# Adaptive-normalised block with a chunked state-space path and multi-window causal pooling

A Trainium2 kernel in raw Bass, and a series of changes to it. Each change is traced through the code, then its result is given.

The kernel streams weight blocks into two `raw` slots; the scalar engine splits off a high part (`split_hi`), the vector engine the remainder (`split_lo`), and the tensor engine multiplies with both. Four turns each handle two channel blocks: `in_weights`, `tables` and `out_weights` build state-space coefficients, `rotate_in` and `rotate_out` run the scan, and `pooling` forms windowed means less `pu` that `pool_high` and `pooling` split into `pool_hi` and `pool_lo`. Buffers of this phase sit from `a_at` upward in bytes that later phases reuse as `in_hi`, `y_raw` and `in_raw`, and `vt` is a view of `pa`. The sync engine issues the loads, the round trips through DRAM and the stores. Every order between engines, and between dependent vector instructions, comes from explicit semaphore counts.

## The inputs

The reference program's inputs, by name, type and shape:

~~~text
x: float32 [1, 1024, 1024]
c: float32 [1, 1024]
w_ada: float32 [1, 1024, 3072]
b_ada: float32 [1, 3072]
norm_pre: float32 [1, 1024]
norm_post: float32 [1, 1024]
w_in: float32 [1, 1024, 6144]
pool_w: float32 [1, 4, 256, 256]
pool_scale: float32 [1, 1024]
ssm_a_re: float32 [1, 64, 64]
ssm_a_im: float32 [1, 64, 64]
ssm_log_dt: float32 [1, 64]
ssm_b_re: float32 [1, 64, 64, 16]
ssm_b_im: float32 [1, 64, 64, 16]
ssm_c_re: float32 [1, 64, 16, 64]
ssm_c_im: float32 [1, 64, 16, 64]
ssm_d: float32 [1, 64, 16]
glu_w: float32 [1, 1024, 1024]
glu_b: float32 [1, 1024]
w_branch_pool: float32 [1, 1024, 1024]
w_branch_ssm: float32 [1, 1024, 1024]
w_out: float32 [1, 1024, 1024]
~~~

## The kernel

This version passes the check below. Parts that the changes do not touch are left out, as marked.

~~~python
from contextlib import ExitStack
import concourse.bass as bass
from concourse import mybir
from concourse.alu_op_type import AluOpType as ALU
ACT = mybir.ActivationFunctionType
F32 = mybir.dt.float32
F32R = mybir.dt.float32r
I32 = mybir.dt.int32
P = 128
D = 1024
KT = D // P
SEQ = 1024
CH = 8
NC = SEQ // CH
HALF = 512
G = 64
SG = 16
NS = 64
GB = P // SG
WINDOWS = (2, 4, 8, 16)
LEVELS = 4
PAD = WINDOWS[-1]
EPS = 1e-6
CF = 80
IO = 32
TILE = 4096
J_G = 0
J_P, W_P = J_G + 5, 5
J_F1, W_F1 = J_P + 4 * 8, W_P + 4 * 6
J_BP, W_BP = J_F1 + 1, W_F1 + 1
J_GLU, W_GLU = J_BP + 4 * 4, W_BP + 4 * 6
J_F3, W_F3 = J_GLU + 4 * 4, W_GLU + 4 * 4
J_BS, W_BS = J_F3 + 2, W_F3 + 2
J_OUT, W_ALL = J_BS + 4 * 2, W_BS + 4 * 2
ACT_HIGH = (0, 2, 4, 6)
# ... lines 36 to 45 left out
    def __init__(self, eng, sem):
        self.eng, self.sem, self.base, self.k, self.turn, self.per = eng, sem, 0, 0, None, 0
    def did(self, ins):
        ins.then_inc(self.sem, 1)
        self.k += 1
    def landed(self):
        v = self.base + self.k
        self.eng.wait_ge(self.sem, v if self.turn is None else self.turn * self.per + v)
    def do(self, ins):
        self.did(ins)
        self.landed()
    def loop(self, turn, per):
        self.base, self.k, self.turn, self.per = self.base + self.k, 0, turn, per
    def end(self, turns):
        assert self.k == self.per, (self.k, self.per)
        self.base, self.k, self.turn = self.base + self.per * turns, 0, None
def build(nc, x, c_d, cols_d, consts_d, a_re_d, a_im_d, log_dt_d, bc_d, w_ada_d, wstream_d, pool_d, w_out_d, out):
    ctx = ExitStack()
    with ctx:
        def sem(name):
            return ctx.enter_context(nc.semaphore(name))
        def psum(name):
            return ctx.enter_context(nc.psum_tensor(name, [P, 2 * HALF], F32))
        cur = [-(-nc.sbuf_base // 64) * 64]
        def at(name, shape, offset, dt=F32):
            return nc.alloc_sbuf_tensor_at(name, shape, dt, offset=offset)
        def nbytes(shape):
            n = 4
            for s in shape[1:]:
                n *= s
            return -(-n // 32) * 32
        def new(name, shape, dt=F32):
            t = at(name, shape, cur[0], dt)
            cur[0] += nbytes(shape)
            return t
# ... lines 81 to 87 left out
        raw_at = cur[0]
        raw = [new(f"raw{s}", [P, KT, P]) for s in range(2)]
        diag = at("diag", [P, CH, P], cur[0] + 3 * TILE)
        w_hi = [new(f"w_hi{s}", [P, KT, P], F32R) for s in range(2)]
        w_lo = [new(f"w_lo{s}", [P, KT, P], F32R) for s in range(2)]
        squares = at("squares", [P, SEQ], raw_at)
        gt = [new(f"gt{s}", [P, SEQ]) for s in range(2)]
        rt = [new(f"rt{s}", [P, SEQ]) for s in range(2)]
        a_at = cur[0]
        b_at, c_at = a_at + 8 * TILE, a_at + 16 * TILE
        cur[0] = a_at + 24 * TILE
        x_tok = at("x_tok", big, a_at)
        coef = at("coef", [P, G, CF], c_at)
        mod_out = at("mod_out", [P, 2, D], c_at + 6 * TILE)
        in_hi = at("in_hi", big, a_at, F32R)
        in_raw = at("in_raw", big, c_at)
        y_raw = at("y_raw", big, b_at)
        in_lo = at("in_lo", big, c_at, F32R)
        ys_raw = at("ys_raw", big, b_at)
        ys_lo = at("ys_lo", big, b_at, F32R)
        wo_raw = at("wo_raw", [P, KT, D], c_at)
        wo_lo = at("wo_lo", [P, KT, D], c_at, F32R)
        wo_hi_big = at("wo_hi", [P, KT, D], a_at, F32R)
        wo_hi_first = [at(f"wo_hi{n}", [P, D], raw_at + o * TILE, F32R) for n, o in enumerate((2, 4, 1))]
        wo_hi = [t[:, :] for t in wo_hi_first] + [wo_hi_big[:, n, :] for n in range(3, KT)]
        p1 = [a_at]
        def ssm(name, shape, dt=F32):
            t = at(name, shape, p1[0], dt)
            p1[0] += nbytes(shape)
            return t
        cf = ssm("cf", [P, GB, IO])
        bc = ssm("bc", [P, 5, GB, SG])
        v = ssm("v", [P, GB, CH, SG])
        wout = ssm("wout", [P, GB, CH, SG])
        cc = ssm("cc", [P, GB, SG])
        win = ssm("win", [P, GB, P])
        ks = ssm("ks", [P, GB, SG])
        dk = ssm("dk", [P, GB, SG])
        toep = ssm("toep", [P, CH, GB, SG])
        taps = ssm("taps", [P, GB, CH, SG])
        u_in = ssm("u_in", [P, GB, NC])
        u_out = ssm("u_out", [P, SEQ])
        st = ssm("st", [P, GB, NC])
        sw = ssm("sw", [P, GB, NC])
        sq = ssm("sq", [P, GB, NC])
        y_act = ssm("y_act", [P, GB, NC])
        cos_t = [ssm(f"cos_t{s}", [P, GB, NC]) for s in range(2)]
        sin_t = [ssm(f"sin_t{s}", [P, GB, NC]) for s in range(2)]
        cfp = ssm("cfp", [P, GB, CF - IO])
        pad = [P, PAD + SEQ]
        pu, pa, pb = ssm("pu", pad), ssm("pa", pad), ssm("pb", pad)
        pfix = ssm("pfix", [P, 2, CH])
        vt = pa[:, PAD:].rearrange("p (g t h) -> p g t h", t=CH, h=SG)
        cos_p, sin_p = st, sw
        pool_hi = ssm("pool_hi", [P, 2, SEQ], F32R)
        pool_lo = ssm("pool_lo", [P, 2, SEQ], F32R)
        assert p1[0] <= cur[0], (p1[0], cur[0])
        cols = new("cols", [P, 56])
        consts = new("consts", [P, 232])
        mod_acc = new("mod_acc", [P, 2 * KT])
        g_col = new("g_col", [P, KT])
        s_col = new("s_col", [P, KT])
        gate_col = new("gate_col", [P, KT])
        glub = new("glub", [P, KT])
        r8 = new("r8", [P, KT, GB])
        stat = new("stat", [P, 6, 8])
        ones = at("ones", [P, P], cur[0])
        pw_raw = new("pw_raw", [P, 4, P])
        gate_row = at("gate_row", [P, D], cur[0])
        silu_row = at("silu_row", [P, D], cur[0])
        pw_hi = new("pw_hi", [P, 4, P], F32R)
        pw_lo = new("pw_lo", [P, 4, P], F32R)
        assert cur[0] <= nc.sbuf_usable_end, cur[0]
        npre, b_ada = cols[:, 0:8], cols[:, 8:32]
        npost, pscale, glu_b = cols[:, 32:40], cols[:, 40:48], cols[:, 48:56]
        ident = consts[:, 0:128]
        sign = consts[:, 128:129]
        inv_n = consts[:, 149:213].rearrange("p (g t c) -> p g t c", t=CH, c=2)
        dmask = consts[:, 213:229]
        ps = [psum("ps0"), psum("ps1")]
        psa = psum("psa")
        psb = psum("psb")
        xt = [psa, psb, ps[1]]
        def scratch(name, shape):
            return nc.dram_tensor(name, shape, F32).ap()
        coef_d = scratch("coef_d", [KT, P, GB * CF])
        k_d = scratch("k_d", [KT, P, GB * SG])
        u_d = scratch("u_d", [KT, P, SEQ])
# ... lines 176 to 194 left out
        dve_step, pool_step = sem("dve_step"), sem("pool_step")
        coef_ready, coef_stored, coef_in = sem("coef_ready"), sem("coef_stored"), sem("coef_in")
        pads_ready = sem("pads_ready")
        v_ready, tables_ready, wout_ready = sem("v_ready"), sem("tables_ready"), sem("wout_ready")
        cfp_in, tables_in = sem("cfp_in"), sem("tables_in")
        a_done, win_ready, k_taken, k_ready = sem("a_done"), sem("win_ready"), sem("k_taken"), sem("k_ready")
# ... lines 201 to 204 left out
        y_done, y_taken, y_stored = sem("y_done"), sem("y_taken"), sem("y_stored")
        pooled, pool_hi_done, pool_lo_done = sem("pooled"), sem("pool_hi_done"), sem("pool_lo_done")
        yp_stored = [sem("yp_stored0"), sem("yp_stored1")]
        gs_stored = [sem("gs_stored0"), sem("gs_stored1")]
# ... lines 209 to 219 left out
        def by_residue(z):
            return z[:, PAD:].rearrange("p (c t) -> p t c", t=CH)
        def half(base, per, i, k):
            return (base + k) // 2 + (per // 2) * i
# ... lines 224 to 234 left out
        MAGIC = 12582912.0
# ... lines 236 to 271 left out
        def rounded(steps, out_, in_, scale):
            steps.do(nc.vector.tensor_scalar(out_, in_, scale, MAGIC, ALU.mult, ALU.add))
            steps.do(nc.vector.tensor_scalar(out_, out_, MAGIC, None, ALU.subtract))
        def exp(steps, out_, in_, width):
            do = steps.do
            tt, stt, ts = nc.vector.tensor_tensor, nc.vector.scalar_tensor_tensor, nc.vector.tensor_scalar
            k, r, p, q = (wide[z][:, 0:width] for z in ("k", "r", "p", "q"))
            do(ts(q, in_, -87.0, 88.0, ALU.max, ALU.min))
            rounded(steps, k, q, 1.4426950408889634)
            do(stt(r, k, -0.693359375, q, ALU.mult, ALU.add))
# ... lines 282 to 290 left out
        def plain_angles(steps):
            do, tt, ts = steps.do, nc.vector.tensor_tensor, nc.vector.tensor_scalar
            exp(steps, par["dt"], par["ldt"], G)
            do(tt(wide["ang"][:, 0:G], par["aim"], par["dt"], ALU.mult))
            do(ts(wide["ang"][:, G:], wide["ang"][:, 0:G], float(CH), None, ALU.mult))
        def magnitudes(steps):
            do, tt, ts = steps.do, nc.vector.tensor_tensor, nc.vector.tensor_scalar
            do(ts(par["are"], par["are"], -1e-4, None, ALU.min))
            do(tt(wide["arg"][:, 0:G], par["are"], par["dt"], ALU.mult))
            do(ts(wide["arg"][:, G:], wide["arg"][:, 0:G], float(CH), None, ALU.mult))
# ... lines 301 to 370 left out
            def power(dst, src, by, n):
                wideb = lambda a: a[:, :, by:by + 1].broadcast_to((P, G, n))
                cmul(pr[:, :, dst:dst + n], pi[:, :, dst:dst + n], pr[:, :, src:src + n], pi[:, :, src:src + n],
                     wideb(pr), wideb(pi), tmp_a[:, :, 0:n], tmp_b[:, :, 0:n])
# ... lines 375 to 403 left out
        def store_out(sp, t):
            parts = [slice(0, HALF), slice(HALF, D)] if t == CH - 1 else [slice(0, D)]
            for n, part in enumerate(parts):
                sp.wait_ge(o_ready, t + 1 + n)
                sp.dma_start(o_view[t][:, part], gt[t % 2][:, part]).then_inc(out_stored[t % 2], 16)
        @block.sync
        def _(sp):
# ... lines 411 to 416 left out
            def load_w(w, before, slot, kt=KT):
                if before is not None:
                    sp.wait_ge(raw_free[slot], before)
                sp.dma_start(raw[slot][:, 0:kt, :], wstream_d[w][:, 0:kt, :]).then_inc(raw_in[slot], 16)
            def load_cf(b):
                sp.dma_start(cf[:, :, :], coef_d[b].rearrange("p (g f) -> p g f", f=CF)[:, :, 0:IO]).then_inc(coef_in, 16)
            def load_cfp(b):
                for q in range(2):
                    half_p = slice(NS * q, NS * q + NS)
                    sp.dma_start(cfp[half_p, :, :], coef_d[b + q][half_p, :].rearrange("p (g f) -> p g f", f=CF)[:, :, IO:CF]).then_inc(cfp_in, 16)
            def unpack_tables(b):
                sp.wait_ge(tables_ready, b // 2 + 1)
                sp.wait_ge(tables_used, b + 1)
                for q in range(2):
                    for dst, src in ((cos_t[q], cos_p), (sin_t[q], sin_p)):
                        for r in range(2):
                            sp.dma_start(dst[NS * r:NS * r + NS, :, :], src[NS * q:NS * q + NS, :, :]).then_inc(tables_in, 16)
            def load_bc(b):
                sp.dma_start(bc[:, :, :, :], bc_d[b].rearrange("p (q g h) -> p q g h", q=5, h=SG)).then_inc(coef_in, 16)
            sp.dma_start(cols[:, :], cols_d).then_inc(small_in, 16)
            sp.dma_start(consts[:, :], consts_d).then_inc(small_in, 16)
            sp.dma_start(silu_row[:, :], c_d).then_inc(c_in, 16)
            sp.dma_start(par["are"], a_re_d).then_inc(small_in, 16)
            sp.dma_start(par["aim"], a_im_d).then_inc(small_in, 16)
            sp.dma_start(par["ldt"], log_dt_d).then_inc(small_in, 16)
            for t in range(CH):
                sp.dma_start(x_tok[:, t, :], x_view[t]).then_inc(tile_in[t], 16)
            load_w(0, None, 0)
            load_w(1, None, 1)
            for k in range(KT):
                sp.dma_start(ada[:, :, k, :],
                             w_ada_d.rearrange("(s k) p m -> k p s m", s=2)[k]).then_inc(ada_in[k], 16)
            def next_w(w):
                load_w(w, w // 2, w % 2)
            sp.dma_start(pw_raw[:, :, :], pool_d[0]).then_inc(pw_in, 16)
            def store_gs(n, j, tile):
                sp.wait_ge(job_out[j % 2], j // 2 + 1)
                sp.dma_start(gs_d[n], tile[:, :]).then_inc(gs_stored[n % 2], 16)
            next_w(2)
            next_w(3)
            sp.wait_ge(h_done, KT)
            load_bc(0)
            next_w(4)
            store_gs(0, J_G, gt[0])
            next_w(5)
            store_gs(1, J_G + 1, gt[1])
            next_w(6)
            store_gs(2, J_G + 2, gt[0])
            sp.wait_ge(coef_ready, 1)
            sp.wait_ge(tabled, 1)
            sp.dma_start(coef_d.rearrange("b p f -> p b f"),
                         coef[:, :, :].rearrange("p (b g) f -> p b (g f)", g=GB)).then_inc(coef_stored, 16)
            store_gs(3, J_G + 3, gt[1])
            next_w(7)
            sp.wait_ge(coef_stored, 16)
            load_cfp(0)
            def store_u(b):
                sp.dma_start(u_d[b], u_out[:, :]).then_inc(u_stored, 16)
            def load_u(b):
                sp.wait_ge(y_done, b + 1)
                sp.wait_ge(u_stored, 16 * b + 32)
                src = u_d[b].rearrange("(g h) (t c) -> t h g c", h=SG, t=CH)
                for t in range(CH):
                    sp.dma_start(u_in[SG * t:SG * t + SG, :, :], src[t]).then_inc(u_loaded, 16)
            def kernel_taps(b):
                sp.wait_ge(k_ready, b + 1)
                sp.dma_start(k_d[b], ks[:, :, :].rearrange("p g h -> p (g h)")).then_inc(k_stored, 16)
                sp.wait_ge(k_stored, 16 * b + 32)
                src = k_d[b].rearrange("(j h) x -> h j x", h=SG)
                for t in range(CH):
                    sp.dma_start(toep[SG * t:SG * t + SG, 0:CH - t, :, :].rearrange("p r g h -> p r (g h)"),
                                 src[:, t:CH, :]).then_inc(toep_in, 16)
            def store_y(b):
                sp.wait_ge(y_taken, b + 2)
                dst = y_d[b].rearrange("(g h) (t c) -> t h g c", h=SG, t=CH)
                for r in range(CH):
                    sp.dma_start(dst[CH - 1 - r], y_act[SG * r:SG * r + SG, :, :]).then_inc(y_stored, 16)
            def store_yp(i, q):
                sp.wait_ge(job_out[1 - q], half(J_P, 8, i, 6 + q) + 1)
                sp.dma_start(yp_d[2 * i + q], rt[q][:, :]).then_inc(yp_stored[q], 16)
            sp.wait_ge(job_out[0], (J_P - 1) // 2 + 1)
            store_u(0)
            load_u(0)
            unpack_tables(0)
            def turn1(i, last):
                n = 2 * i
                def w(k):
                    load_w(W_P + 6 * i + k, half(W_P, 6, i, k), (W_P + k) % 2)
                w(3)
                w(4)
                kernel_taps(n)
                sp.wait_ge(wout_ready, n + 1)
                load_cf(n + 1)
                load_bc(n + 1)
                w(5)
                sp.wait_ge(job_out[1], half(J_P, 8, i, 2) + 1)
                store_u(n + 1)
                w(6)
                load_u(n + 1)
                store_y(n)
                w(7)
                kernel_taps(n + 1)
                sp.wait_ge(wout_ready, n + 2)
                if not last:
                    load_cf(n + 2)
                    load_bc(n + 2)
                    load_cfp(n + 2)
                w(8)
                if not last:
                    sp.wait_ge(pw_ready, i + 1)
                    sp.dma_start(pw_raw[:, :, :], pool_d[i + 1]).then_inc(pw_in, 16)
                    sp.wait_ge(job_out[0], half(J_P, 8, i, 5) + 1)
                    store_u(n + 2)
                    load_u(n + 2)
                    unpack_tables(n + 2)
                    store_y(n + 1)
                    store_yp(i, 0)
                    store_yp(i, 1)
            for i in range(4):
                turn1(i, i == 3)
            def load_yp(n):
                sp.dma_start(in_raw[:, n, :], yp_d[n]).then_inc(tile_in[n], 16)
            store_gs(4, J_F1 - 3, u_out)
            sp.wait_ge(pool_lo_done, KT)
            sp.wait_ge(yp_stored[0], 16 * 4)
            sp.wait_ge(yp_stored[1], 16 * 4)
            load_yp(0)
            load_yp(1)
            store_y(KT - 1)
            sp.wait_ge(mm_done, J_F1)
            for n in range(2, 6):
                load_yp(n)
            for q in range(2):
                store_yp(3, q)
            for q in range(2):
                sp.wait_ge(yp_stored[q], 16 * 5)
                load_yp(6 + q)
            sp.dma_start(silu_row[:, :], c_d).then_inc(c_in, 16)
            next_w(W_BP + 2)
            store_gs(5, J_F1, gt[1])
            sp.wait_ge(y_stored, 16 * CH * KT + 16)
            sp.wait_ge(gs_stored[0], 16 * 3)
# ... lines 559 to 624 left out
        def _(act):
            fn = nc.scalar.activation
            def split_hi(before, slot, after=None):
                act.wait_ge(raw_in[slot], 16 * before + 16)
                if after is not None:
                    act.wait_ge(mm_done, after + 1)
                fn(w_hi[slot][:, :, :], raw[slot][:, :, :], ACT.Copy).then_inc(hi_done, 1)
# ... lines 632 to 646 left out
            def shift_sum(k):
                act.wait_ge(mod_prod, k + 1)
                fn(rt[k % 2][:, :], rt[k % 2][:, :], ACT.Copy, accum_out=mod_acc[:, k:k + 1]).then_inc(mod_sum, 1)
# ... lines 650 to 663 left out
            def evac(j, slot, dst, func, **kw):
                act.wait_ge(mm_done, j + 1)
                src = ps[slot][:, :]
                if len(dst.shape) == 3:
                    src = src.rearrange("p (t c) -> p t c", c=NC)
                fn(dst, src, func, **kw).then_inc(job_out[slot], 1)
            def gate_job(j, dst):
                evac(j, j % 2, dst[:, :], ACT.Tanh, scale=0.5)
# ... lines 672 to 677 left out
            def win_out(b):
                act.wait_ge(turned, b + 1)
                fn(win[:, :, :].rearrange("p g q -> p (g q)"), psa[:, :], ACT.Copy).then_inc(win_ready, 1)
            def taps_out(b):
                act.wait_ge(a_done, b + 2)
                act.wait_ge(k_stored, 16 * b + 16)
                fn(ks[:, :, :].rearrange("p g h -> p (g h)"), psb[:, 0:P], ACT.Copy).then_inc(k_taken, 1)
# ... lines 685 to 690 left out
            def order_taps(b):
                act.wait_ge(toep_in, 16 * CH * b + 16 * CH)
                act.wait_ge(y_done, b + 1)
                fn(taps[:, :, :, :], toep[:, :, :, :].rearrange("p r g h -> p g r h"), ACT.Copy).then_inc(taps_ready, 1)
            def swap_z(b):
                act.wait_ge(z_ready, b + 1)
                fn(sw[0:NS, :, :], st[NS:P, :, :], ACT.Copy)
                fn(sw[NS:P, :, :], st[0:NS, :, :], ACT.Copy, scale=-1.0).then_inc(swapped, 1)
            def y_out(b):
                act.wait_ge(y_done, b + 2)
                act.wait_ge(y_stored, 16 * CH * b + 16)
                fn(y_act[:, :, :].rearrange("p g c -> p (g c)"), psb[:, :], ACT.Gelu_apprx_tanh).then_inc(y_taken, 1)
            def pool_high(n, q, i):
                act.wait_ge(pooled, n + 2)
                if q == 0:
                    act.wait_ge(mm_done, 8 * i + J_P)
                fn(pool_hi[:, q, :].rearrange("p (t c) -> p t c", c=NC), by_residue(pb if i % 2 == 0 else pa),
                   ACT.Copy).then_inc(pool_hi_done, 1)
            evac(J_P - 1, 0, u_out[:, :], ACT.Copy)
            split_hi(3, 0, J_P - 1)
            win_out(0)
            for s in range(2):
                act.wait_ge(gs_stored[s], 32)
            def turn1(i, last):
                n = 2 * i
                def hi(k):
                    split_hi(half(W_P, 6, i, k), (W_P + k) % 2, J_P + 8 * i + k - 2)
                def out(k, dst, func):
                    evac(J_P + 8 * i + k, (J_P + k) % 2, dst, func)
                def states(b):
                    taps_out(b)
                    swap_x(b)
                    swap_z(b)
                    order_taps(b)
                act.wait_ge(pooled, n + 1)
                out(0, by_residue(pu), ACT.Copy)
                hi(2)
                states(n)
                out(1, gt[0][:, :], ACT.Silu)
                hi(3)
                act.wait_ge(u_stored, 16 * n + 32)
                out(2, u_out[:, :], ACT.Copy)
                pool_high(n, 0, i)
                hi(4)
                y_out(n)
                win_out(n + 1)
                act.wait_ge(pooled, n + 2)
                out(3, by_residue(pu), ACT.Copy)
                hi(5)
                act.wait_ge(pw_in, 16 * i + 16)
                act.wait_ge(mm_done, J_P + 8 * i)
                fn(pw_hi[:, :, :], pw_raw[:, :, :], ACT.Copy).then_inc(pw_hi_done, 1)
                pool_high(n + 1, 1, i)
                states(n + 1)
                out(4, gt[1][:, :], ACT.Silu)
                hi(6)
                act.wait_ge(u_stored, 16 * n + 48)
                if last:
                    gate_job(J_F1 - 3, u_out)
                else:
                    out(5, u_out[:, :], ACT.Copy)
                hi(7)
                y_out(n + 1)
                if not last:
                    win_out(n + 2)
            for i in range(4):
                turn1(i, i == 3)
            def hi_at(w, after):
                split_hi(w // 2, w % 2, after)
            act.wait_ge(mm_done, J_F1)
            for n in range(KT):
                if n == 6:
                    act.wait_ge(job_out[0], (J_F1 - 1) // 2 + 1)
                    gate_job(J_F1, gt[1])
                act.wait_ge(tile_in[n], 32)
                fn(in_hi[:, n, :], in_raw[:, n, :], ACT.Copy).then_inc(in_hi_done, 1)
            act.wait_ge(c_in, 32)
            fn(silu_row[:, :], silu_row[:, :], ACT.Silu).then_inc(silu_ready, 1)
            act.wait_ge(gs_stored[1], 16 * 3)
            with act.Fori(0, 4) as i:
                def hi2(k, w=None):
                    w = k if w is None else w
                    split_hi(half(W_BP, 6, i, w), k % 2, J_BP + 4 * i + k - 2)
                hi2(1)
                evac(J_BP + 4 * i, 0, gt[0][:, :], ACT.Tanh, scale=0.5)
                hi2(2)
                hi2(3, 5)
                evac(J_BP + 4 * i + 2, 0, gt[1][:, :], ACT.Tanh, scale=0.5)
                hi2(4, 6)
            act.wait_ge(mm_done, J_GLU)
            act.wait_ge(y_loaded, 16 * KT)
            for n in range(KT):
                fn(in_hi[:, n, :], y_raw[:, n, :], ACT.Copy).then_inc(in_hi_done, 1)
                if n == 2:
                    hi_at(W_GLU + 1, J_GLU - 1)
            with act.Fori(0, 4) as i:
                def hi3(k):
                    split_hi(half(W_GLU, 4, i, k), k % 2, J_GLU + 4 * i + k - 2)
# ... lines 789 to 805 left out
            def m_high(n, q):
                act.wait_ge(m_sum, n + 1)
                fn(m_hi[:, n, :], rt[q][:, :], ACT.Copy).then_inc(m_hi_done, 1)
            def wo_high(n):
                act.wait_ge(tile_in[n], 16 * 3)
                fn(wo_hi[n], wo_raw[:, n, :], ACT.Copy).then_inc(in_hi_done, 1)
# ... lines 812 to 843 left out
        def _(dve):
# ... lines 845 to 848 left out
            def split_lo(nth, slot):
                dve.wait_ge(hi_done, nth)
                tt(w_lo[slot][:, :, :], raw[slot][:, :, :], w_hi[slot][:, :, :].bitcast(F32),
                   ALU.subtract).then_inc(raw_free[slot], 1)
            def row_sum(scratch_, row, acc):
                return stt(scratch_, row, 1.0, silu_row[:, :], ALU.mult, ALU.mult, accum_out=acc)
# ... lines 855 to 888 left out
                if k:
                    split_h(k - 1)
            split_h(KT - 1)
            split_lo(2, 1)
            dve.sem_inc(y_taken, 1)
            magnitudes(steps)
            split_lo(3, 0)
            dve.wait_ge(angle_ready, 1)
            factors(steps)
            powers(steps)
            split_lo(4, 1)
            in_out_coefficients(steps)
            split_lo(5, 0)
            dve.wait_ge(tabled, 1)
            dve.wait_ge(coef_ready, 1)
            dve.wait_ge(h_done, KT)
            dve.wait_ge(xt_done, KT)
            nc.vector.tensor_copy(cf[:, :, :], coef[:, 0:GB, 0:IO]).then_inc(coef_in, 16)
            dve.wait_ge(coef_stored, 16)
            dve.wait_ge(coef_in, 32)
            nc.vector.memset(toep[:, :, :, :], 0.0).then_inc(pads_ready, 1)
            nc.vector.memset(sq[:, :, 0:1], 0.0).then_inc(pads_ready, 1)
            for z in (pu, pa, pb):
                nc.vector.memset(z[:, 0:PAD], 0.0).then_inc(pads_ready, 1)
            dve.wait_ge(pads_ready, 5)
            dve.sem_inc(pooled, 1)
            dve.sem_inc(tables_used, 1)
            dve.sem_inc(x_taken, 1)
            def bcast(ap, axis, n):
                shape = list(ap.shape)
                shape.insert(axis, n)
                return ap.unsqueeze(axis).broadcast_to(tuple(shape))
            def in_weights(b):
                dve.wait_ge(coef_in, 32 * b + 32)
                dve.wait_ge(a_done, b + 1)
                dve.wait_ge(wout_ready, b)
                did(tt(vt[:, :, :, :], bcast(cf[:, :, 8:16], 3, SG), bcast(bc[:, 1, :, :], 2, CH), ALU.mult))
                did(ts(cc[:, :, :], bc[:, 2, :, :], sign, None, ALU.mult))
                do(tt(v[:, :, :, :], bcast(cf[:, :, 0:8], 3, SG), bcast(bc[:, 0, :, :], 2, CH), ALU.mult))
                tt(v[:, :, :, :], v[:, :, :, :], vt[:, :, :, :], ALU.add).then_inc(v_ready, 1)
            def tables(b):
                dve.wait_ge(cfp_in, 16 * b + 32)
                dve.wait_ge(v_ready, b + 1)
                dve.wait_ge(sq_ready, b)
                ear, eai = cfp[:, :, 0:8], cfp[:, :, 8:16]
                ebr, ebi = cfp[:, :, 16:32], cfp[:, :, 32:48]
                cos4 = cos_p[:, :, :].rearrange("p g (a b) -> p g a b", b=16)
                sin4 = sin_p[:, :, :].rearrange("p g (a b) -> p g a b", b=16)
                vt4 = vt[:, :, :, :]
                did(tt(cos4, bcast(ear, 3, 16), bcast(ebr, 2, 8), ALU.mult))
                do(tt(vt4, bcast(eai, 3, 16), bcast(ebi, 2, 8), ALU.mult))
                do(tt(cos4, cos4, vt4, ALU.subtract))
                did(tt(sin4, bcast(eai, 3, 16), bcast(ebr, 2, 8), ALU.mult))
                do(tt(vt4, bcast(ear, 3, 16), bcast(ebi, 2, 8), ALU.mult))
                tt(sin4, sin4, vt4, ALU.add).then_inc(tables_ready, 1)
            def out_weights(b):
                dve.wait_ge(tables_ready, b // 2 + 1)
                dve.wait_ge(v_ready, b + 1)
                dve.wait_ge(y_done, b + 1)
                dve.wait_ge(pool_lo_done, 2 * (b // 2) + b % 2)
                did(tt(vt[:, :, :, :], bcast(cf[:, :, 24:32], 3, SG), bcast(bc[:, 3, :, :], 2, CH), ALU.mult))
                do(tt(wout[:, :, :, :], bcast(cf[:, :, 16:24], 3, SG), bcast(bc[:, 2, :, :], 2, CH), ALU.mult))
                tt(wout[:, :, :, :], wout[:, :, :, :], vt[:, :, :, :], ALU.add).then_inc(wout_ready, 1)
            in_weights(0)
            split_lo(6, 1)
            tables(0)
            out_weights(0)
            split_lo(7, 0)
            def d_skip(b):
                dve.wait_ge(k_taken, b + 1)
                do(tt(dk[96:P, :, :], bc[96:P, 4, :, :], dmask[96:P, :].unsqueeze(1).broadcast_to((32, GB, SG)),
                      ALU.mult))
                tt(ks[96:P, :, :], ks[96:P, :, :], dk[96:P, :, :], ALU.add).then_inc(k_ready, 1)
            def rotate_in(b):
                flat = lambda a: a[:, :, :].rearrange("p g c -> p (g c)")
                dve.wait_ge(tables_in, 128 * (b // 2) + 128)
                dve.wait_ge(swapped, 2 * b + 1)
                did(tt(flat(sw), flat(sw), flat(sin_t[b % 2]), ALU.mult))
                tt(flat(st), psa[:, :], flat(cos_t[b % 2]), ALU.mult).then_inc(x_taken, 1)
                dve.wait_ge(x_taken, b + 2)
                steps.landed()
                do(tt(flat(st), flat(st), flat(sw), ALU.add))
                for g in range(GB):
                    ins = nc.vector.tensor_tensor_scan(st[:, g, :], r8[:, b, g:g + 1].broadcast_to((P, NC)),
                                                       st[:, g, :], 0.0, ALU.mult, ALU.add)
                    if g < GB - 1:
                        did(ins)
                ins.then_inc(z_ready, 1)
            def rotate_out(b):
                flat = lambda a: a[:, :, :].rearrange("p g c -> p (g c)")
                dve.wait_ge(swapped, 2 * b + 2)
                did(tt(flat(sw), flat(sw), flat(sin_t[b % 2]), ALU.mult))
                tt(flat(st), flat(st), flat(cos_t[b % 2]), ALU.mult).then_inc(tables_used, 1)
                dve.wait_ge(tables_used, b + 2)
                steps.landed()
                tt(sq[:, :, 1:NC], st[:, :, 0:NC - 1], sw[:, :, 0:NC - 1], ALU.subtract).then_inc(sq_ready, 1)
            def pooling(n, q, i, slot, jk):
                dve.wait_ge(job_out[slot], half(J_P, 8, i, jk) + 1)
                dve.wait_ge(v_ready, 2 * i + 2)
                dve.wait_ge(wout_ready, 2 * i + 1 + q)
                s, o = pu, pa
                for l in range(i + 1):
                    d = 1 << l
                    do(tt(o[:, PAD:], s[:, PAD:], s[:, PAD - d:PAD - d + SEQ], ALU.add))
                    s, o = o, (pb if o is pa else pa)
                did(stt(o[:, PAD:], s[:, PAD:], 1.0 / WINDOWS[i], pu[:, PAD:], ALU.mult, ALU.subtract))
                head = lambda z: z[:, PAD:PAD + 2 * CH].rearrange("p (c t) -> p c t", t=CH)
                do(tt(pfix[:, :, :], head(s), inv_n[:, i, :, :].rearrange("p t c -> p c t"), ALU.mult))
                tt(head(o), pfix[:, :, :], head(pu), ALU.subtract).then_inc(pooled, 1)
                dve.wait_ge(pool_hi_done, n + 1)
                tt(pool_lo[:, q, :].rearrange("p (t c) -> p t c", c=NC), by_residue(o),
                   pool_hi[:, q, :].bitcast(F32).rearrange("p (t c) -> p t c", c=NC),
                   ALU.subtract).then_inc(pool_lo_done, 1)
            def yp_out(i, q):
                slot = 1 - q
                dve.wait_ge(mm_done, J_P + 8 * i + 6 + q + 1)
                dve.wait_ge(yp_stored[q], 16 * i + 16)
                stt(rt[q][:, :], ps[slot][:, :], pscale[:, bass.ds(2 * i + q, 1)], gt[q][:, :],
                    ALU.mult, ALU.mult).then_inc(job_out[slot], 1)
            def pool_weights_low(i):
                dve.wait_ge(pw_hi_done, i + 1)
                tt(pw_lo[:, :, :], pw_raw[:, :, :], pw_hi[:, :, :].bitcast(F32), ALU.subtract).then_inc(pw_ready, 1)
            for i in range(4):
                n = 2 * i
                def lo(k, i=i):
                    split_lo(W_P + 6 * i + k + 1, (W_P + k) % 2)
                lo(2)
                d_skip(n)
                rotate_in(n)
                rotate_out(n)
                lo(3)
                in_weights(n + 1)
                pooling(n, 0, i, 1, 0)
                lo(4)
                out_weights(n + 1)
                lo(5)
                pooling(n + 1, 1, i, 0, 3)
                d_skip(n + 1)
                pool_weights_low(i)
                rotate_in(n + 1)
                rotate_out(n + 1)
                lo(6)
                if i < 3:
                    in_weights(n + 2)
                    tables(n + 2)
                lo(7)
                if i < 3:
                    out_weights(n + 2)
                yp_out(i, 0)
                yp_out(i, 1)
            for n in range(KT):
                dve.wait_ge(in_hi_done, n + 1)
                tt(in_lo[:, n, :], in_raw[:, n, :], in_hi[:, n, :].bitcast(F32), ALU.subtract).then_inc(in_lo_done, 1)
            dve.wait_ge(silu_ready, 2)
            with dve.Fori(0, 4) as i:
                def lo2(k):
                    split_lo(4 * i + J_BP + k - 7, k % 2)
                def m1_out(q):
                    k = 2 * q + 1
                    dve.wait_ge(job_out[0], half(J_BP, 4, i, 2 * q) + 1)
                    dve.wait_ge(mm_done, 4 * i + J_BP + k + 1)
                    dve.wait_ge(m1_stored[q], 16 * i + 16)
                    stt(rt[q][:, :], gt[q][:, :], 1.0, ps[1][:, :], ALU.add, ALU.mult).then_inc(job_out[1], 1)
                lo2(1)
                lo2(2)
                m1_out(0)
                for q in range(2):
                    dve.wait_ge(raw_in[1 - q], 16 * half(W_BP, 6, i, 3 + q) + 16)
                    row_sum((psa, psb)[q][:, :], raw[1 - q][:, :, :].rearrange("p k m -> p (k m)"),
                            mod_acc[:, q:q + 1]).then_inc(raw_free[1 - q], 1)
                for q in range(2):
                    dve.wait_ge(raw_free[1 - q], half(W_BP, 6, i, 3 + q) + 1)
                    stt(gate_col[:, bass.ds(2 * i + q, 1)], mod_acc[:, q:q + 1], b_ada[:, bass.ds(2 * i + q + 16, 1)],
                        npost[:, bass.ds(2 * i + q, 1)], ALU.add, ALU.mult).then_inc(gate_taken, 1)
                lo2(3)
                lo2(4)
                m1_out(1)
                dve.wait_ge(gate_taken, 2 * i + 2)
            for n in range(KT):
                dve.wait_ge(in_hi_done, KT + n + 1)
                tt(in_lo[:, n, :], y_raw[:, n, :], in_hi[:, n, :].bitcast(F32), ALU.subtract).then_inc(in_lo_done, 1)
# ... lines 1070 to 1078 left out
                def lo3(k):
                    split_lo(4 * i + J_GLU + k - 7, k % 2)
# ... lines 1081 to 1094 left out
            def wo_low(n):
                dve.wait_ge(in_hi_done, 3 * KT + n + 1)
                tt(wo_lo[:, n, :], wo_raw[:, n, :], wo_hi[n].bitcast(F32), ALU.subtract).then_inc(in_lo_done, 1)
# ... lines 1098 to 1113 left out
            def turn4(i, last):
                for q in range(2):
                    if not (last and q == 1):
                        split_lo(2 * i + J_BS + q + 1 - 7, (q + 1) % 2)
                    merge(i, q, last and q == 1)
# ... lines 1119 to 1142 left out
        def _(pe):
# ... lines 1144 to 1161 left out
            def plain(j, w, xs, arrives=None, transposed=False):
                pe.wait_ge(raw_free[w % 2], w // 2 + 1)
                product(j + 1 if j < J_P else j - 7, j // 2 or None, j % 2, *xs, arrives=arrives, transposed=transposed)
# ... lines 1165 to 1180 left out
            def part_a1(b):
                pe.wait_ge(v_ready, b + 1)
                pe.wait_ge(x_taken, b + 1)
                for g in range(GB):
# ... lines 1185 to 1199 left out
            def part_c(b):
                pe.wait_ge(sq_ready, b + 1)
                pe.wait_ge(wout_ready, b + 1)
                pe.wait_ge(k_taken, b + 1)
                pe.wait_ge(taps_ready, b + 1)
# ... lines 1205 to 1210 left out
            def turn1(i, last):
                def job(k):
                    pe.wait_ge(raw_free[(W_P + k) % 2], half(W_P, 6, i, k) + 1)
                    product(W_P + 6 * i + k + 1, half(J_P, 8, i, k), (J_P + k) % 2, *h)
                def pool_product(q):
                    slot = 1 - q
                    pe.wait_ge(job_out[slot], half(J_P, 8, i, 6 + q))
                    for k in range(2):
                        for p, (a, b) in enumerate(((pw_hi, pool_hi), (pw_hi, pool_lo), (pw_lo, pool_hi))):
                            for f in range(2):
                                last_ = mm(ps[slot][:, f * HALF:f * HALF + HALF], a[:, 2 * q + k, :],
                                           b[:, k, f * HALF:f * HALF + HALF],
                                           start=k == 0 and p == 0, stop=k == 1 and p == 2)
                    last_.then_inc(mm_done, 1)
                n = 2 * i
                job(0)
                part_a2(n)
                part_b(n)
                job(1)
                job(2)
                part_c(n)
                part_a1(n + 1)
                job(3)
                part_a2(n + 1)
                part_b(n + 1)
                job(4)
                job(5)
                part_c(n + 1)
                if not last:
                    part_a1(n + 2)
                pe.wait_ge(pw_ready, i + 1)
                pe.wait_ge(pool_lo_done, n + 2)
                for q in range(2):
                    pool_product(q)
# ... lines 1245 to 1248 left out
                def job2(k, w, xs):
                    pe.wait_ge(raw_free[k % 2], half(W_BP, 6, i, w) + 1)
                    product(4 * i + J_BP + k - 7, half(J_BP, 4, i, k), k % 2, *xs,
                            arrives=(in_lo_done, 0) if k == 1 else None)
# ... lines 1253 to 1273 left out
            def out_tile(t, k, f, first, final):
                for q, (a, b) in enumerate(((m_hi, wo_hi[k]), (m_hi, wo_lo[:, k, :]), (m_lo, wo_hi[k]))):
                    ins = mm(ps[t % 2][:, f * HALF:f * HALF + HALF], a[:, k, t * P:t * P + P],
                             b[:, f * HALF:f * HALF + HALF], start=first and q == 0, stop=final and q == 2)
                return ins
# ... lines 1279 to 1293 left out
def kernel(x, c, w_ada, b_ada, norm_pre, norm_post, w_in, pool_w, pool_scale,
# ... lines 1295 to 1299 left out
    def column(vec):
        return np.asarray(vec).reshape(-1, P).T
    def tiles(w):
        w = np.asarray(w)
        return w.reshape(w.shape[0] // P, P, w.shape[1] // P, P).transpose(2, 1, 0, 3)
# ... lines 1305 to 1328 left out
    for q, w in enumerate(WINDOWS):
        consts[:, 129 + 4 * q:133 + 4 * q] = [1.0 if (2 << l) <= w else 0.0 for l in range(LEVELS)]
        consts[:, 145 + q] = 1.0 / w
        for t in range(CH):
            for ch in range(2):
                consts[:, 149 + 16 * q + 2 * t + ch] = 1.0 / min(w, 8 * ch + t + 1)
    for h in range(SG):
        consts[P - SG + h, 213 + h] = 1.0
    def stack(top, low):
        return np.concatenate([np.moveaxis(np.asarray(top), 1, 0), np.moveaxis(np.asarray(low), 1, 0)], 0)
# ... lines 1339 to 1351 left out
    args = [nc.dram_tensor(k, a.shape, mybir.dt.from_np(a.dtype), kind="ExternalInput").ap()
            for k, a in arrays.items()]
    args.append(nc.dram_tensor("out", (1, SEQ, D), F32, kind="ExternalOutput").ap())
# ... lines 1355 to 1358 left out
~~~

## The check

Each version is built for the chip and then run in the instruction-level simulator with its race detector on. The run must end, and the outputs must be finite and agree with the reference within bounds. A version can fail by a data race (a PSUM bank conflict among them), a semaphore race, a deadlock, NaN or inf, wrong values, a read of memory that it has not written, or a refusal by the build. The simulator fills memory that was never written with NaN and refuses most reads of bytes that still belong to an earlier tile.

## Change 1, to the kernel above

~~~diff
--- before.py
+++ after.py
@@ -120,6 +120,9 @@
         v = ssm("v", [P, GB, CH, SG])
         wout = ssm("wout", [P, GB, CH, SG])
         cc = ssm("cc", [P, GB, SG])
+        cos_t = [ssm(f"cos_t{s}", [P, GB, NC]) for s in range(2)]
+        sin_t = [ssm(f"sin_t{s}", [P, GB, NC]) for s in range(2)]
+        cfp = ssm("cfp", [P, GB, CF - IO])
         win = ssm("win", [P, GB, P])
         ks = ssm("ks", [P, GB, SG])
         dk = ssm("dk", [P, GB, SG])
@@ -131,9 +134,6 @@
         sw = ssm("sw", [P, GB, NC])
         sq = ssm("sq", [P, GB, NC])
         y_act = ssm("y_act", [P, GB, NC])
-        cos_t = [ssm(f"cos_t{s}", [P, GB, NC]) for s in range(2)]
-        sin_t = [ssm(f"sin_t{s}", [P, GB, NC]) for s in range(2)]
-        cfp = ssm("cfp", [P, GB, CF - IO])
         pad = [P, PAD + SEQ]
         pu, pa, pb = ssm("pu", pad), ssm("pa", pad), ssm("pb", pad)
         pfix = ssm("pfix", [P, 2, CH])
@@ -740,7 +740,6 @@
                 act.wait_ge(pw_in, 16 * i + 16)
                 act.wait_ge(mm_done, J_P + 8 * i)
                 fn(pw_hi[:, :, :], pw_raw[:, :, :], ACT.Copy).then_inc(pw_hi_done, 1)
-                pool_high(n + 1, 1, i)
                 states(n + 1)
                 out(4, gt[1][:, :], ACT.Silu)
                 hi(6)
@@ -750,6 +749,7 @@
                 else:
                     out(5, u_out[:, :], ACT.Copy)
                 hi(7)
+                pool_high(n + 1, 1, i)
                 y_out(n + 1)
                 if not last:
                     win_out(n + 2)
@@ -945,7 +945,7 @@
                 dve.wait_ge(tables_ready, b // 2 + 1)
                 dve.wait_ge(v_ready, b + 1)
                 dve.wait_ge(y_done, b + 1)
-                dve.wait_ge(pool_lo_done, 2 * (b // 2) + b % 2)
+                dve.wait_ge(pool_lo_done, b)
                 did(tt(vt[:, :, :, :], bcast(cf[:, :, 24:32], 3, SG), bcast(bc[:, 3, :, :], 2, CH), ALU.mult))
                 do(tt(wout[:, :, :, :], bcast(cf[:, :, 16:24], 3, SG), bcast(bc[:, 2, :, :], 2, CH), ALU.mult))
                 tt(wout[:, :, :, :], wout[:, :, :, :], vt[:, :, :, :], ALU.add).then_inc(wout_ready, 1)
@@ -984,8 +984,8 @@
                 tt(sq[:, :, 1:NC], st[:, :, 0:NC - 1], sw[:, :, 0:NC - 1], ALU.subtract).then_inc(sq_ready, 1)
             def pooling(n, q, i, slot, jk):
                 dve.wait_ge(job_out[slot], half(J_P, 8, i, jk) + 1)
-                dve.wait_ge(v_ready, 2 * i + 2)
-                dve.wait_ge(wout_ready, 2 * i + 1 + q)
+                dve.wait_ge(v_ready, min(n + 2, KT))
+                dve.wait_ge(tables_ready, min((n + 1) // 2 + 1, KT // 2))
                 s, o = pu, pa
                 for l in range(i + 1):
                     d = 1 << l
@@ -1022,7 +1022,6 @@
                 lo(4)
                 out_weights(n + 1)
                 lo(5)
-                pooling(n + 1, 1, i, 0, 3)
                 d_skip(n + 1)
                 pool_weights_low(i)
                 rotate_in(n + 1)
@@ -1031,6 +1030,7 @@
                 if i < 3:
                     in_weights(n + 2)
                     tables(n + 2)
+                pooling(n + 1, 1, i, 0, 3)
                 lo(7)
                 if i < 3:
                     out_weights(n + 2)
~~~

The change places `cos_t`, `sin_t` and `cfp` before `win` in SBUF, moves the second `pooling` and `pool_high` of each turn later, and rewrites the waits of `pooling` and `out_weights`. Two things are to be checked: whether `pa` and `vt`, which share bytes, are never in use at once, and whether every buffer at its new offset is finished with before `load_yp` writes `in_raw` there.

`vt` is `pa[:, PAD:]`. The vector queue uses these bytes in the order `in_weights(n + 1)`, first `pooling`, `out_weights(n + 1)`, `in_weights(n + 2)`, `tables(n + 2)`, second `pooling`, `out_weights(n + 2)`. Each `pooling` awaits the `v_ready` and `tables_ready` counts left just before it, `out_weights(b)` awaits `pool_lo_done` at b, and `in_weights(b)` awaits `wout_ready` at b. In turn 3 the `do` of `d_skip(7)` separates `out_weights(7)` from the last `pooling`. This place holds.

`cos_t`, `sin_t` and `cfp` take 17920 bytes per partition ahead of `win`, so `y_act` moves from `a_at` + 46080 to 64000 and ends at 68096. `in_raw` starts at 65536, so its row 0 covers the last 2560 bytes of `y_act`.

`load_yp(0)` is issued before `store_y(KT - 1)`, the line that awaits `y_taken` for block 7. Its earlier waits cover `gate_job(J_F1 - 3, u_out)`, `pool_lo_done` at 8 and the `yp` stores of turns 0 to 2. On the scalar queue `gate_job` and `pool_high(7, 1, 3)` both precede `y_out(7)`, so nothing orders `y_out(7)`'s write of `y_act` against the load: a data race.

Verdict: it fails with a data race.

Result: the version failed with a data race.

~~~text
RaceCondition: Single-core race (core 0)
WRITE(in_raw_70) without proper synchronization with prior op WRITE(y_act_101) which is Activation instruction #168, but this WRITE is only synchronized with Activation instructions through #167. The current op is SDMA packets on HWDGE queue of SP (qSPDynamicHW) engines 0,1,2,3,4,5,6,7,8,9,10,11,12,13,14,15 (#325 on engine 0).
Prior Instruction I-1469 : ACT Activation wait:S[y_stored]>=912 out=[dt.float32@y_act_101_set:[[1024, 128], [1, 1024]]] in=[dt.float32@psb_set:[[1024, 128], [1, 1024]], 0, 1, 0] func=ActivationFunctionType.Gelu_apprx_tanh  update:S[y_taken]++1
[cut]
~~~

## Change 2, to the kernel above

~~~diff
--- before.py
+++ after.py
@@ -120,6 +120,9 @@
         v = ssm("v", [P, GB, CH, SG])
         wout = ssm("wout", [P, GB, CH, SG])
         cc = ssm("cc", [P, GB, SG])
+        cos_t = [ssm(f"cos_t{s}", [P, GB, NC]) for s in range(2)]
+        sin_t = [ssm(f"sin_t{s}", [P, GB, NC]) for s in range(2)]
+        cfp = ssm("cfp", [P, GB, CF - IO])
         win = ssm("win", [P, GB, P])
         ks = ssm("ks", [P, GB, SG])
         dk = ssm("dk", [P, GB, SG])
@@ -131,9 +134,6 @@
         sw = ssm("sw", [P, GB, NC])
         sq = ssm("sq", [P, GB, NC])
         y_act = ssm("y_act", [P, GB, NC])
-        cos_t = [ssm(f"cos_t{s}", [P, GB, NC]) for s in range(2)]
-        sin_t = [ssm(f"sin_t{s}", [P, GB, NC]) for s in range(2)]
-        cfp = ssm("cfp", [P, GB, CF - IO])
         pad = [P, PAD + SEQ]
         pu, pa, pb = ssm("pu", pad), ssm("pa", pad), ssm("pb", pad)
         pfix = ssm("pfix", [P, 2, CH])
@@ -740,7 +740,6 @@
                 act.wait_ge(pw_in, 16 * i + 16)
                 act.wait_ge(mm_done, J_P + 8 * i)
                 fn(pw_hi[:, :, :], pw_raw[:, :, :], ACT.Copy).then_inc(pw_hi_done, 1)
-                pool_high(n + 1, 1, i)
                 states(n + 1)
                 out(4, gt[1][:, :], ACT.Silu)
                 hi(6)
@@ -750,6 +749,7 @@
                 else:
                     out(5, u_out[:, :], ACT.Copy)
                 hi(7)
+                pool_high(n + 1, 1, i)
                 y_out(n + 1)
                 if not last:
                     win_out(n + 2)
@@ -921,7 +921,6 @@
             def in_weights(b):
                 dve.wait_ge(coef_in, 32 * b + 32)
                 dve.wait_ge(a_done, b + 1)
-                dve.wait_ge(wout_ready, b)
                 did(tt(vt[:, :, :, :], bcast(cf[:, :, 8:16], 3, SG), bcast(bc[:, 1, :, :], 2, CH), ALU.mult))
                 did(ts(cc[:, :, :], bc[:, 2, :, :], sign, None, ALU.mult))
                 do(tt(v[:, :, :, :], bcast(cf[:, :, 0:8], 3, SG), bcast(bc[:, 0, :, :], 2, CH), ALU.mult))
@@ -945,7 +944,6 @@
                 dve.wait_ge(tables_ready, b // 2 + 1)
                 dve.wait_ge(v_ready, b + 1)
                 dve.wait_ge(y_done, b + 1)
-                dve.wait_ge(pool_lo_done, 2 * (b // 2) + b % 2)
                 did(tt(vt[:, :, :, :], bcast(cf[:, :, 24:32], 3, SG), bcast(bc[:, 3, :, :], 2, CH), ALU.mult))
                 do(tt(wout[:, :, :, :], bcast(cf[:, :, 16:24], 3, SG), bcast(bc[:, 2, :, :], 2, CH), ALU.mult))
                 tt(wout[:, :, :, :], wout[:, :, :, :], vt[:, :, :, :], ALU.add).then_inc(wout_ready, 1)
@@ -984,8 +982,6 @@
                 tt(sq[:, :, 1:NC], st[:, :, 0:NC - 1], sw[:, :, 0:NC - 1], ALU.subtract).then_inc(sq_ready, 1)
             def pooling(n, q, i, slot, jk):
                 dve.wait_ge(job_out[slot], half(J_P, 8, i, jk) + 1)
-                dve.wait_ge(v_ready, 2 * i + 2)
-                dve.wait_ge(wout_ready, 2 * i + 1 + q)
                 s, o = pu, pa
                 for l in range(i + 1):
                     d = 1 << l
@@ -1022,7 +1018,6 @@
                 lo(4)
                 out_weights(n + 1)
                 lo(5)
-                pooling(n + 1, 1, i, 0, 3)
                 d_skip(n + 1)
                 pool_weights_low(i)
                 rotate_in(n + 1)
@@ -1031,6 +1026,7 @@
                 if i < 3:
                     in_weights(n + 2)
                     tables(n + 2)
+                pooling(n + 1, 1, i, 0, 3)
                 lo(7)
                 if i < 3:
                     out_weights(n + 2)
~~~

The change places `cos_t`, `sin_t` and `cfp` before `win`, moves the second `pooling` and `pool_high` of each turn later, and deletes waits on `wout_ready`, `v_ready` and `pool_lo_done` from three vector functions. Two things are to be checked: whether `y_act` at its new offset is clear of `in_raw` while `load_yp` runs, and whether accesses to `vt` and `pa` stay ordered.

The 17920 bytes moved ahead of `win` put `y_act` at `a_at` + 64000 to 68096, while row 0 of `in_raw` starts at 65536. `load_yp(0)` is issued before `store_y(KT - 1)` and awaits nothing that follows `y_out(7)` on the scalar queue. So `y_act` is not clear of `in_raw`, but that load is issued after all four turns.

`vt` is `pa[:, PAD:]`, and turn 0 meets it first. The last instruction of `in_weights(1)` reads `vt`, adds it into `v` and increments `v_ready`. The next vector instruction is the first of `pooling(0, 0, 0, 1, 0)`, which writes `o[:, PAD:]` with `o` = `pa`. Its only wait left is `job_out[1]` at `half(5, 8, 0, 0)` + 1 = 3, raised by the scalar engine's `out(0, by_residue(pu), ACT.Copy)`, which does not depend on `in_weights(1)`.

No semaphore count therefore orders the write of `pa` after that read: a data race. The staleness that the Trainium skill ("VectorE: DVE Perf Modes") measures on one queue is a read after a write, so this write after a read breaks the check's rule; the `y_act` overlap could harm a chip's result.

Verdict: it fails with a data race.

Result: the version failed with a data race.

~~~text
RaceCondition: Single-core race (core 0)
WRITE(pa_103) without proper synchronization with prior op READ(pa_103) which is DVE instruction #222, but this WRITE is only synchronized with DVE instructions through #221.
Prior Instruction I-2203 : DVE TensorTensor wait:S[dve_step]>=153 out=[dt.float32@v_83_set:[[1024, 128], [1, 1024]]] in=[dt.float32@v_83_set:[[1024, 128], [1, 1024]], dt.float32@pa_103_set+16:[[1040, 128], [1, 1024]]] op=AluOpType.add  update:S[v_ready]++1
Current Instruction I-2205 : DVE TensorTensor wait:S[job_out1]>=3 out=[dt.float32@pa_103_set+16:[[1040, 128], [1, 1024]]] in=[dt.float32@pu_102_set+16:[[1040, 128], [1, 1024]], dt.float32@pu_102_set+15:[[1040, 128], [1, 1024]]] op=AluOpType.add  update:S[dve_step]++1
~~~

## Change 3, to the kernel above

~~~diff
--- before.py
+++ after.py
@@ -740,7 +740,6 @@
                 act.wait_ge(pw_in, 16 * i + 16)
                 act.wait_ge(mm_done, J_P + 8 * i)
                 fn(pw_hi[:, :, :], pw_raw[:, :, :], ACT.Copy).then_inc(pw_hi_done, 1)
-                pool_high(n + 1, 1, i)
                 states(n + 1)
                 out(4, gt[1][:, :], ACT.Silu)
                 hi(6)
@@ -750,6 +749,7 @@
                 else:
                     out(5, u_out[:, :], ACT.Copy)
                 hi(7)
+                pool_high(n + 1, 1, i)
                 y_out(n + 1)
                 if not last:
                     win_out(n + 2)
@@ -921,7 +921,6 @@
             def in_weights(b):
                 dve.wait_ge(coef_in, 32 * b + 32)
                 dve.wait_ge(a_done, b + 1)
-                dve.wait_ge(wout_ready, b)
                 did(tt(vt[:, :, :, :], bcast(cf[:, :, 8:16], 3, SG), bcast(bc[:, 1, :, :], 2, CH), ALU.mult))
                 did(ts(cc[:, :, :], bc[:, 2, :, :], sign, None, ALU.mult))
                 do(tt(v[:, :, :, :], bcast(cf[:, :, 0:8], 3, SG), bcast(bc[:, 0, :, :], 2, CH), ALU.mult))
@@ -945,7 +944,7 @@
                 dve.wait_ge(tables_ready, b // 2 + 1)
                 dve.wait_ge(v_ready, b + 1)
                 dve.wait_ge(y_done, b + 1)
-                dve.wait_ge(pool_lo_done, 2 * (b // 2) + b % 2)
+                dve.wait_ge(pool_lo_done, b)
                 did(tt(vt[:, :, :, :], bcast(cf[:, :, 24:32], 3, SG), bcast(bc[:, 3, :, :], 2, CH), ALU.mult))
                 do(tt(wout[:, :, :, :], bcast(cf[:, :, 16:24], 3, SG), bcast(bc[:, 2, :, :], 2, CH), ALU.mult))
                 tt(wout[:, :, :, :], wout[:, :, :, :], vt[:, :, :, :], ALU.add).then_inc(wout_ready, 1)
@@ -984,8 +983,8 @@
                 tt(sq[:, :, 1:NC], st[:, :, 0:NC - 1], sw[:, :, 0:NC - 1], ALU.subtract).then_inc(sq_ready, 1)
             def pooling(n, q, i, slot, jk):
                 dve.wait_ge(job_out[slot], half(J_P, 8, i, jk) + 1)
-                dve.wait_ge(v_ready, 2 * i + 2)
-                dve.wait_ge(wout_ready, 2 * i + 1 + q)
+                dve.wait_ge(v_ready, min(n + 2, KT))
+                dve.wait_ge(tables_ready, min((n + 1) // 2 + 1, KT // 2))
                 s, o = pu, pa
                 for l in range(i + 1):
                     d = 1 << l
@@ -1022,7 +1021,6 @@
                 lo(4)
                 out_weights(n + 1)
                 lo(5)
-                pooling(n + 1, 1, i, 0, 3)
                 d_skip(n + 1)
                 pool_weights_low(i)
                 rotate_in(n + 1)
@@ -1031,6 +1029,7 @@
                 if i < 3:
                     in_weights(n + 2)
                     tables(n + 2)
+                pooling(n + 1, 1, i, 0, 3)
                 lo(7)
                 if i < 3:
                     out_weights(n + 2)
~~~

The change moves the second `pooling` and `pool_high` of each turn later, drops the `wout_ready` waits from `in_weights` and `pooling`, and gives `pooling` new counts on `v_ready` and `tables_ready`. Two things are to be checked: whether `out_weights` has finished reading `vt` before `in_weights` or `pooling` overwrites those bytes, and whether the moved calls get every semaphore count they await in each turn.

The last instruction of `out_weights(b)` reads `vt`. Before `in_weights(b + 1)` the vector queue always holds `d_skip(b)`, whose `do` waits on `dve_step` for the later `dk` product. VectorE's queue is strict FIFO (the Trainium skill, "PSUM — Partial Sum Buffer"), so that wait covers the read. Before the first `pooling` of a turn, `in_weights(n + 1)` was the last reader, and `v_ready` at n + 2 covers it. Before the second, `in_weights(n + 2)` and `tables(n + 2)` leave `v_ready` at n + 3 and `tables_ready` at i + 2, exactly the awaited counts. In turn 3 the caps give 8 and 4, and `d_skip(7)` covers `out_weights(7)`. In return, `out_weights(b)` awaits `pool_lo_done` at b, the number of poolings issued before it.

The second `pooling` awaits `job_out[0]` from `out(3, by_residue(pu), ACT.Copy)`, which precedes `states(n + 1)`. `pool_high(n + 1, 1, i)` awaits `pooled` at n + 3, one initial plus n + 2 poolings. The calls now ahead of that `pooling` need `load_cf`, `load_bc` and `load_cfp` of n + 2, issued once `wout_ready` is n + 2, and scalar work queued before `pool_high`. Every count arrives.

Verdict: it passes the check.

Result: the version passed the check.
